# A change to a kernel

A Trainium2 kernel in raw Bass. Each change is traced through the code before it is run; then its result is given, and at the end why.

## The inputs

From the reference program:

~~~python
D_MODEL = 1024
BATCH = 1
SEQ = 512
DEPTH = 2
N_MIXERS = 2
N_RET_LAYERS = (DEPTH + 1) // 2
N_DIFF_LAYERS = DEPTH // 2
RMS_EPS = 1e-6
RET_HEADS = 4
RET_DK = D_MODEL // RET_HEADS
RET_DV = 2 * RET_DK
RET_CHUNK = 128
ROPE_BASE = 10000.0
RET_IN = 2 * RET_HEADS * RET_DK + 2 * RET_HEADS * RET_DV
DIFF_HEADS = 8
DIFF_DH = D_MODEL // (2 * DIFF_HEADS)
DIFF_DV = 2 * DIFF_DH
DIFF_IN = 4 * DIFF_HEADS * DIFF_DH + DIFF_HEADS * DIFF_DV
Q_BLOCK = 128
NEG_BIG = -1e30
REL_BUCKETS = 32
REL_MAX_EXACT = REL_BUCKETS // 2
REL_MAX_DIST = 128
D_FF = -(-8 * D_MODEL // (3 * 256)) * 256
kernel_name = "hybrid_retention_diffattn_sandwich"
_drawn_inputs = setup_inputs
def setup_inputs(seed: int = 0) -> dict:
    key = jax.random.key(seed)
    ks = jax.random.split(key, 12)
    f32 = jnp.float32
    nrm = jax.random.normal
    return {
        "x": nrm(ks[0], (BATCH, SEQ, D_MODEL), f32),
        "norm_gains": 1.0 + 0.05 * nrm(ks[1], (DEPTH, 4, D_MODEL), f32),
        "ret_w_in": nrm(ks[2], (N_RET_LAYERS, D_MODEL, RET_IN), f32) * D_MODEL ** -0.5,
        "ret_w_out": nrm(ks[3], (N_RET_LAYERS, RET_HEADS * RET_DV, D_MODEL), f32)
                     * (RET_HEADS * RET_DV) ** -0.5,
        "diff_w_in": nrm(ks[4], (N_DIFF_LAYERS, D_MODEL, DIFF_IN), f32) * D_MODEL ** -0.5,
        "diff_w_out": nrm(ks[5], (N_DIFF_LAYERS, DIFF_HEADS * DIFF_DV, D_MODEL), f32)
                      * (DIFF_HEADS * DIFF_DV) ** -0.5,
        "diff_lambda": 0.1 * nrm(ks[6], (N_DIFF_LAYERS, 4, DIFF_DH), f32),
        "diff_subln": 1.0 + 0.05 * nrm(ks[7], (N_DIFF_LAYERS, DIFF_DV), f32),
        "rel_bias_table": 0.5 * nrm(ks[8], (REL_BUCKETS, DIFF_HEADS), f32),
        "ffn_w_gate": nrm(ks[9], (DEPTH, D_MODEL, D_FF), f32) * D_MODEL ** -0.5,
        "ffn_w_up": nrm(ks[10], (DEPTH, D_MODEL, D_FF), f32) * D_MODEL ** -0.5,
        "ffn_w_down": nrm(ks[11], (DEPTH, D_FF, D_MODEL), f32) * D_FF ** -0.5,
    }
def setup_inputs(seed=0):
    import zlib
    import numpy as np
    out = dict(_drawn_inputs(seed))
    spreads = {}
    factors = {}
    for name, (base, spread) in spreads.items():
        noise = np.random.default_rng([zlib.crc32(name.encode()), seed]).standard_normal(out[name].shape)
        drawn = base * np.exp(spread * noise) if base else spread * noise
        out[name] = __import__('jax').numpy.asarray(drawn.astype(out[name].dtype))
    for name, factor in factors.items():
        out[name] = (out[name] * factor).astype(out[name].dtype)
    return out
~~~

## The kernel

This version passes the check below. Parts that the changes do not touch are left out, as marked.

~~~python
from contextlib import ExitStack
import concourse.bass as bass
import numpy as np
from concourse import mybir
F32 = mybir.dt.float32
F32R = mybir.dt.float32r
BF16 = mybir.dt.bfloat16
ACT = mybir.ActivationFunctionType
ALU = mybir.AluOpType
AX_X = mybir.AxisListType.X
P = 128
S = 512
D = 1024
ST = S // P
KT = D // P
EPS = 1e-6
BANK = 512
# ... lines 18 to 30 left out
UNIT = 2048
HALF = UNIT // 2
# ... lines 33 to 53 left out
PRIME = 2
# ... lines 55 to 79 left out
RET_RAW = [dict(B11=0, B21=1, Q=2, K=3, B12=2, B22=3), dict(Q=0, K=2, B11=3, B12=1, B22=0, B21=2),
# ... lines 81 to 86 left out
OUT_SLOT = dict(T3=0, T2=1, B11=2, T1=0, B21=1, B22=2, T4=0)
# ... lines 88 to 92 left out
def unit(h, f):
    return RET_UNITS.index((h, f))
def seventh(l, n):
    return l * len(SEVEN) + n - PLAIN + 1
def build(nc, A, out):
# ... lines 98 to 100 left out
    with ExitStack() as ctx:
        def sb(name, shape, dt=F32, within=ctx):
            return within.enter_context(nc.sbuf_tensor(name, shape, dt))
        def sem(name):
            return ctx.enter_context(nc.semaphore(name))
# ... lines 106 to 108 left out
        h_hi = sb("h_hi", [P, KT, S], F32R)
        h_lo = sb("h_lo", [P, KT, S], F32R)
# ... lines 111 to 115 left out
        g_pre = sb("g_pre", [P, D])
# ... lines 117 to 128 left out
        with ExitStack() as one:
            cs = sb("cs", [P, 2, S], within=one)
        g_post = sb("g_post", [P, D])
        with ExitStack() as ret:
            with ExitStack() as sums:
                ret_early = sb("ret_early", [P, 4, HALF], within=sums)
            gated = sb("gated", [P, ST, RET_DV], within=ret)
            in_hi = sb("in_hi", [P, PACKED], F32R, ret)
            in_lo = sb("in_lo", [P, PACKED], F32R, ret)
            decay = sb("decay", [P, S], within=ret)
            qk_hi = sb("qk_hi", [P, 4, S], F32R, ret)
            qk_lo = sb("qk_lo", [P, 4, S], F32R, ret)
            rv_hi = sb("rv_hi", [P, ST, RET_DV], F32R, ret)
            s3_hi = sb("s3_hi", [P, HALF], F32R, ret)
            sb("under_spare_acts", [P, 2 * UNIT + 6 * HALF], within=ret)
            with ExitStack() as sums:
                rv_sum = sb("rv_sum", [P, ST, RET_DV], within=sums)
# ... lines 146 to 152 stand in the diff
            sil = sb("sil", [P, 2, S], within=ffn)
            spare_hi = sb("spare_hi", [P, UNIT], F32R, ffn)
            spare_lo = sb("spare_lo", [P, UNIT], F32R, ffn)
            act_hi = [sb(f"act_hi{i}", [P, 2, S], F32R, ffn) for i in range(3)]
            with ExitStack() as sums:
                act_sum = [sb(f"act_sum{i}", [P, 2, S], within=sums) for i in range(3)]
            act_lo = [sb(f"act_lo{i}", [P, 2, S], F32R, ffn) for i in range(3)]
            with ExitStack() as sums:
                down_sum = sb("down_sum", [P, 2, HALF], within=sums)
            t4_hi = sb("t4_hi", [P, HALF], F32R, ffn)
            t4_lo = sb("t4_lo", [P, HALF], F32R, ffn)
            mix = sb("mix", [P, 2, BANK], within=ffn)
        with ExitStack() as diff:
            oT = sb("oT", [P, KT, S], within=diff)
# ... lines 167 to 171 left out
            o_n = [sb(f"o_n{j}", [P, S], within=diff) for j in range(GROUP)]
            nbias = [sb(f"nbias{j}", [P, S], within=diff) for j in range(GROUP)]
            sb("under_spare", [P, 2 * UNIT], within=diff)
            aT_hi = sb("aT_hi", [P, PACKED], F32R, diff)
            aT_lo = sb("aT_lo", [P, PACKED], F32R, diff)
            lg0 = sb("lg0", [P, 2, PACKED], within=diff)
# ... lines 178 to 182 left out
        ps = ctx.enter_context(nc.psum_tensor("ps", [P, 8 * BANK], F32))
        def bank(b, n=1):
            return ps[:, b * BANK:(b + n) * BANK]
# ... lines 186 to 193 left out
        w_hi_made = sem("w_hi_made")
        w_split = sem("w_split")
# ... lines 196 to 200 left out
        first_turned = sem("first_turned")
        first_h_hi = sem("first_h_hi")
        first_h_split = sem("first_h_split")
        zeros_made = sem("zeros_made")
        ones_made = sem("ones_made")
# ... lines 206 to 208 left out
        first_hi_made = sem("first_hi_made")
        first_split = sem("first_split")
# ... lines 211 to 215 left out
        gpre_in = sem("gpre_in")
# ... lines 217 to 259 left out
        ret_in = [sem(f"ret_in{i}") for i in range(4)]
# ... lines 261 to 340 left out
        def turned_rows(c, t):
            b = 2 * (t % 2) if c == 0 else 2 * t
            return bank(b, 2).rearrange("p (k s) -> p k s", k=KT)
        def v_rows(t, last=False):
            b = 7 if last and t >= 2 else v_bank[t // 2]
# ... lines 346 to 351 stand in the diff
            return (w_hi[slot][:], w_lo[slot][:]) if slot < 2 else (spare_hi[:], spare_lo[:])
        def quarter(ap):
            return ap.rearrange("p (k n) -> p k n", k=4)
        flat_tmp = tmp[:].rearrange("p a d -> p (a d)")
        p1 = flat_tmp[:, 2 * D:2 * D + BANK]
        c12 = flat_tmp[:, 2 * D + BANK:3 * D]
        u2, u4 = mix[:, 0, :], mix[:, 1, :]
        sil1 = sil[:, 0, :]
        t4_sum = g_pre[:]
# ... lines 361 to 364 left out
        def form(l, f):
# ... lines 366 to 369 left out
            return tuple(w[:, half * HALF:(half + 1) * HALF] for w in weight_parts(slot))
        def piece(l, n, f):
            at = (4 * (n - PLAIN) + BLOCKS.index(f)) % 6
            if at < 2:
                return flat_tmp[:, at * HALF:(at + 1) * HALF]
            slot = (GU_U[l] + at // 2 - 1) % 2
            return raw[slot][:, at % 2 * HALF:(at % 2 + 1) * HALF]
# ... lines 377 to 404 left out
        def ret_raw(h, f):
            i = RET_RAW[h][f]
            return raw[1 - i][:] if i < 2 else x[:, 2 * i - 4:2 * i - 2, :].rearrange("p a d -> p (a d)")
        def ret_sum(h, f):
            return ret_raw(h, {"T1": "B11", "T2": "B11", "T3": "B12", "T4": "B21"}[f])
        def ret_count(h, f):
            same = [n for n in RET_LOADS[:RET_LOADS.index((h, f)) + 1] if RET_RAW[n[0]][n[1]] == RET_RAW[h][f]]
            return 16 * len(same)
        def ret_parts(h, f):
            return weight_parts(unit(h, f) % 3)
# ... lines 415 to 502 left out
        def _(sp):
            def load(u, slot, src):
                sp.wait_ge(w_split, u - 1 + PRIME)
# ... lines 506 to 510 left out
            def load_ret(h, f):
# ... lines 512 to 516 left out
                elif (h, f) == (0, "B12"):
                    sp.wait_ge(w_split, unit(0, "Q") + 1 + PRIME)
                elif (h, f) == (0, "B22"):
                    sp.wait_ge(w_split, unit(0, "K") + 1 + PRIME)
                elif h:
                    g, old = {"Q": (h - 1, "T2"), "K": (h - 1, "T3"), "B11": (h - 1, "B22"), "B12": (h - 1, "T4"),
                              "B22": (h, "Q"), "B21": (h, "K")}[f]
                    sp.wait_ge(w_split, unit(g, old) + 1 + PRIME)
# ... lines 525 to 532 left out
                if (h, f) == (0, "B11"):
                    sp.dma_start(dst[:, 0:2, :], src[:, 0:2, :]).then_inc(first_in, 16)
                    load_row(1)
                    sp.dma_start(dst[:, 2:4, :], src[:, 2:4, :]).then_inc(ret_in[0], 16)
                    return
                sp.dma_start(dst, src).then_inc(ret_in[RET_RAW[h][f]], 16)
# ... lines 539 to 541 left out
            def load_out(f):
                k, n0 = 4 * (f[1] == "2"), BANK * (f[2] == "2")
                sp.dma_start(quarter(out_whole(f)), close_w[0][:, k:k + 4, n0:n0 + BANK]).then_inc(loaded(f)[0], 16)
# ... lines 545 to 555 left out
            def first_closing():
                u0 = CLOSERS[0][0]
                last = RET_HEADS - 1
                sp.wait_ge(w_split, unit(last, "T2") + 1 + PRIME)
                sp.wait_ge(ret_t_made, RET_SUMS.at(0, last, "T4"))
                load_out("B11")
                sp.wait_ge(w_split, unit(last, "T3") + 1 + PRIME)
                load_out("B12")
                sp.wait_ge(w_split, unit(last, "B22") + 1 + PRIME)
# ... lines 565 to 568 left out
                sp.wait_ge(w_split, unit(last, "T4") + 1 + PRIME)
                load_y(1, turned_heads(1))
                sp.wait_ge(w_used, unit(last, "T4") + 1 + PRIME)
# ... lines 572 to 580 left out
                sp.dma_start(g_pre[:], spread(A["norm_gains"][0][2], D)).then_inc(gpre_in, 16)
# ... lines 582 to 590 left out
            def closing(c):
# ... lines 592 to 606 left out
                if c < 3:
                    nxt = A["norm_gains"][(c + 1) // 2][2 * ((c + 1) % 2)]
                    sp.dma_start(g_pre[:], spread(nxt, D)).then_inc(gpre_in, 16)
# ... lines 610 to 625 left out
            def load_piece(l, n, f):
# ... lines 627 to 630 left out
                elif p < 6:
                    sp.wait_ge(w_split, GU_U[l] + p // 2 + 2 + PRIME)
# ... lines 633 to 680 left out
            for half in range(2):
                cols = slice(half * D // 2, (half + 1) * D // 2)
                sp.wait_ge(x_added, 4 * ST + half)
                sp.dma_start(out[0, S - P:S, cols], x[:, ST - 1, cols]).then_inc(out_done, 16)
# ... lines 685 to 691 stand in the diff
            def rsqrt(mean_sq, ms_sem, ms_n, out_ap, done, cols):
                nc.gpsimd.tensor_tensor(out_ap, mean_sq, eps[:, 0:cols], ALU.add).then_inc(ms_sem, 1)
                pool.wait_ge(ms_sem, ms_n)
                nc.gpsimd.tensor_tensor(out_ap, out_ap, expo[:, 0:cols], ALU.pow).then_inc(done, 1)
# ... lines 696 to 739 left out
            high, rest = weight_parts(u % 2)
            pool.wait_ge(w_hi_made, u + 1)
# ... lines 742 to 748 left out
        def _(act):
            act.dma_start(g_pre[0:1, :], A["norm_gains"][0][0:1, :]).then_inc(gpre_in, 16)
# ... lines 751 to 755 left out
            def prep(u, slot, high=None, used=None, size=UNIT):
                act.wait_ge(w_used, (u - 1 if used is None else used) + PRIME)
                act.wait_ge(raw_in[slot], 8 * (u - RETO_U - slot) + 16)
                high = w_hi[slot][:] if high is None else high
                nc.scalar.activation(high, raw[slot][:, 0:size], ACT.Copy).then_inc(w_hi_made, 1)
            def mean_square(src, col, done, before):
                for s, count in before:
                    if isinstance(count, int) and count == 0:
                        continue
                    act.wait_ge(s, count)
                n = src.shape[-1]
                nc.scalar.activation(junk[:, 0:n], src, ACT.Square, scale=n ** -0.5, accum_out=ssq[:, col:col + 1]).then_inc(done, 1)
            def pre_square(c, t):
# ... lines 769 to 772 left out
                before = [(pre_ssq, ST * c + t)]
# ... lines 774 to 776 left out
            def pre_high(c, t):
                act.wait_ge(pre_turned, ST * c + t + 1)
                nc.scalar.activation(h_hi[:, :, t * P:(t + 1) * P],
                                     turned_rows(c, t), ACT.Copy).then_inc(h_hi_made, 1)
            def post_square(c, t):
# ... lines 782 to 785 left out
                before = [(post_ssq, ST * c + t)]
# ... lines 787 to 789 left out
            def boundary(c):
                nxt = CLOSERS[c][0] + CLOSERS[c][1]
                if c == 3:
# ... lines 793 to 795 left out
                    for half, (done, count, col) in enumerate(((half_done, 1, 12),
                                                               (w_used, CLOSERS[3][0] + CLOSERS[3][1] + PRIME, 3))):
                        act.wait_ge(done, count)
# ... lines 799 to 816 left out
            def a_high(c, i, slot):
# ... lines 818 to 824 left out
                nc.scalar.activation(act_parts[slot][0][:], src, ACT.Copy).then_inc(a_hi_made, 1)
            def down_high(l, f):
# ... lines 827 to 837 left out
                nc.scalar.activation(weight_parts(down_slot(l, f))[0], down_whole(f), ACT.Copy).then_inc(dn_hi, 1)
# ... lines 839 to 843 left out
                nc.scalar.activation(down_act(l, f)[0], down_left(LEFT[f]), ACT.Copy).then_inc(dn_hi, 1)
            def keep_rows(l):
                for t in range(ST):
# ... lines 847 to 850 left out
                    nc.scalar.activation(kept_row(t), bank(2 * t, 2), ACT.Copy).then_inc(dn_copied, 1)
# ... lines 852 to 873 left out
            def out_high(f):
# ... lines 875 to 878 left out
                else:
                    act.wait_ge(w_used, unit(last, {"T3": "T3", "T2": "B22", "B11": "T4"}[f]) + 1 + PRIME)
# ... lines 881 to 884 left out
                nc.scalar.activation(weight_parts(OUT_SLOT[f])[0], out_whole(f), ACT.Copy).then_inc(out_hi_made, 1)
            def out_left_high(f):
# ... lines 887 to 890 left out
                else:
                    act.wait_ge(w_used, unit(last, {"T3": "T1", "T2": "T2", "B11": "B22"}[f]) + 1 + PRIME)
# ... lines 893 to 896 left out
                nc.scalar.activation(out_act(f)[0], out_left(LEFT[f]), ACT.Copy).then_inc(out_hi_made, 1)
            def out_by_seven():
# ... lines 899 to 911 left out
                nc.scalar.activation(spare_hi[:], down_raw[:, 2, :], ACT.Copy).then_inc(w_hi_made, 1)
# ... lines 913 to 943 left out
            def form_high(l, n, f):
                if n > PLAIN:
                    act.wait_ge(form_used, USED.at(l, n - 1, f))
                else:
                    done = {"B11": 3, "T2": 3, "T1": 4, "T3": 4, "B21": 2, "B22": 2, "T4": 0}[f]
                    act.wait_ge(w_used, GU_U[l] + done + PRIME)
# ... lines 950 to 955 left out
                nc.scalar.activation(form(l, f)[0], src, ACT.Copy).then_inc(form_hi_made, 1)
            def left_high(l, f):
# ... lines 958 to 960 left out
                nc.scalar.activation(left(f)[0], left_sum(f), ACT.Copy).then_inc(s_hi_made, 1)
# ... lines 962 to 966 left out
            def copy_p1(l, n):
# ... lines 968 to 970 left out
                nc.scalar.activation(p1, bank(quarter_bank(n, "a")), ACT.Copy).then_inc(p1_copied, 1)
# ... lines 972 to 981 left out
            def gate_up(l):
# ... lines 983 to 995 left out
                for n in SEVEN:
# ... lines 997 to 1009 left out
                        prep(DN_U[l], first)
                        a_high(2 * l + 1, 0, first)
                    first_silu(l, n)
# ... lines 1013 to 1018 stand in the diff
                nc.scalar.activation(w_hi[0][:, cols], ret_raw(0, "B11")[:, cols], ACT.Copy).then_inc(done, 1)
            def first_h_high(half, turned, done):
                act.wait_ge(turned, 1)
                nc.scalar.activation(h_hi[:, 4 * half:4 * half + 4, 0:P], turned_rows(0, 0)[:, 4 * half:4 * half + 4, :],
                                     ACT.Copy).then_inc(done, 1)
            act.wait_ge(first_in, 16)
            first_w_high(0, first_hi_made)
            first_h_high(0, first_turned, first_h_hi)
            first_w_high(1, first_hi_made)
            pre_square(0, 1)
            act.wait_ge(ret_in[0], 16)
            first_w_high(2, first_hi_made)
            first_w_high(3, w_hi_made)
            first_h_high(1, pre_turned, h_hi_made)
            def whole_row(t):
                act.wait_ge(h_split, t + 1)
                a1 = ret_early[:, 0:2, :].rearrange("p a (k n) -> p (a k) n", k=4)
                nc.scalar.activation(a1[:, :, t * P:(t + 1) * P], turned_rows(0, t), ACT.Copy).then_inc(a_whole, 1)
            pre_square(0, 2)
            def second_high(half, turned, done):
# ... lines 1039 to 1045 stand in the diff
                    act.wait_ge(w_used, u - 2 + PRIME)
                if f[0] == "T":
                    act.wait_ge(ret_t_made, RET_SUMS.at(0, h, f))
                    src = ret_sum(h, f)
                else:
                    act.wait_ge(ret_in[RET_RAW[h][f]], ret_count(h, f))
                    src = ret_raw(h, f)
                nc.scalar.activation(ret_parts(h, f)[0], src, ACT.Copy).then_inc(w_hi_made, 1)
            def ret_left_high(f):
                act.wait_ge(s_made, RET_S_SUMS.at(0, 0, f))
                nc.scalar.activation(ret_left(f)[0], ret_left_sum(f), ACT.Copy).then_inc(s_hi_made, 1)
            def qk_high(h, j):
# ... lines 1058 to 1060 left out
                nc.scalar.activation(qk_hi[:, 2 * j:2 * j + 2, :], tmp[:, 0, :].rearrange("p (a s) -> p a s", a=2),
                                     ACT.Copy).then_inc(qk_hi_made, 1)
            def copy_first(h, t):
                if h or t:
                    act.wait_ge(w_used, unit(h, "B11") + 1 + PRIME)
                else:
                    act.wait_ge(first_row, 1)
                if h:
                    act.wait_ge(ret_mm, ST * h)
                nc.scalar.activation(rv_sum[:, t, :], bank(ret_banks(h, "a") + t), ACT.Copy).then_inc(ret_p1_copied, 1)
            def inner_high(h):
                act.wait_ge(inner_first, h + 1)
                act.wait_ge(inner_rest, h + 1)
                nc.scalar.activation(in_hi[:], flat_tmp[:, 0:PACKED], ACT.Copy).then_inc(inner_hi_made, 1)
            def v_rows_high(h, half):
                for t in (2 * half, 2 * half + 1):
                    if half == 0:
                        act.wait_ge(w_used, unit(h, "B21") + 1 + PRIME)
# ... lines 1079 to 1082 left out
                    nc.scalar.activation(rv_hi[:, t, :], src, ACT.Copy).then_inc(rv_hi_made, 1)
# ... lines 1084 to 1090 left out
            def store_y(h):
# ... lines 1092 to 1094 left out
                for t in range(ST):
# ... lines 1096 to 1098 left out
                    nc.scalar.activation(staged(t), bank(turned_y(h, t)).rearrange("p (a s) -> p a s", a=4),
                                         ACT.Copy).then_inc(yT_made, 1)
                    if (h, t) == (RET_HEADS - 1, 1):
                        out_high("T1")
                for half in range(2):
# ... lines 1104 to 1114 stand in the diff
            unit_high(0, "Q")
            act.dma_start(lam_tile, spread(A["diff_lambda"][0][0], 4 * DIFF_DH)).then_inc(lam_in, 16)
            act.dma_start(subg[:, 0:1], A["diff_subln"].rearrange("a (d b) -> (a d) b", b=1)).then_inc(lam_in, 16)
            pre_high(0, 3)
            act.wait_ge(bias_mm, 1)
            nc.scalar.activation(tmp[0:DIFF_HEADS, 1, 0:640], ps[0:DIFF_HEADS, 6 * BANK:6 * BANK + 640], ACT.Copy).then_inc(bias_cp, 1)
            act.wait_ge(h_split, ST)
            for t in range(2):
                act_op = nc.scalar.activation(ret_left_sum("A22")[:, :, t * P:(t + 1) * P], later_row(t, 4), ACT.Copy)
# ... lines 1124 to 1126 left out
            unit_high(0, "K")
# ... lines 1128 to 1132 left out
            unit_high(0, "T1")
            ret_left_high("S2")
            qk_high(0, 0)
            unit_high(0, "T2")
            unit_high(0, "T3")
# ... lines 1138 to 1193 left out
            def q_high(j, b):
                nc.scalar.activation(q_hi[:, j, :], bank(b), ACT.Copy, scale=-(DIFF_DH ** -0.5)).then_inc(q_hi_made, 1)
            def k_high(j, b):
                nc.scalar.activation(k_hi[:, j, :], bank(b), ACT.Copy).then_inc(k_hi_made, 1)
            def v_high(half, last=False):
                nc.scalar.activation(v_parts[:, 2 * half:2 * half + 2, :, 0, :], two_rows(half, last), ACT.Copy).then_inc(v_hi_made, 1)
# ... lines 1200 to 1205 left out
            def aT_high(head):
                act.wait_ge(a_turned, head + 1)
                nc.scalar.activation(aT_hi[:], turned_maps, ACT.Copy).then_inc(aT_hi_made, 1)
# ... lines 1209 to 1282 left out
        def _(dve):
            nc.vector.memset(zeros[:], 0.0).then_inc(zeros_made, 1)
            nc.vector.memset(rel[BUCKETS:BUCKETS + 1, :], MASKED).then_inc(set_up, 1)
            dve.sem_inc(w_split, PRIME)
# ... lines 1287 to 1289 left out
            def low(out_ap, whole, high, done):
                nc.vector.tensor_tensor(out_ap, whole, high.bitcast(F32), ALU.subtract).then_inc(done, 1)
            def prep(u, slot, place=None):
                high, rest = weight_parts(slot if place is None else place)
                dve.wait_ge(w_hi_made, u + 1)
                low(rest, raw[slot][:], high, w_split)
            def pre_scale(c, t):
                dve.wait_ge(pre_rstd, ST * c + t + 1)
                if t == 0 and c:
                    dve.wait_ge(gpre_in, 16 * (c + 1))
# ... lines 1300 to 1307 left out
                if (c, t) == (0, 0):
                    dve.wait_ge(g_spread, 1)
                    for half, done in enumerate((first_scaled, pre_scaled)):
                        cols = slice(half * BANK, (half + 1) * BANK)
                        nc.vector.scalar_tensor_tensor(out=tmp[:, 2, cols], in0=x[:, 0, cols], scalar=rstd[:, 4:5],
                                                       in1=bank(6 + half), op0=ALU.mult, op1=ALU.mult).then_inc(done, 1)
# ... lines 1314 to 1378 left out
            def a_low(c, i, slot):
                dve.wait_ge(a_hi_made, CLOSER_BASE[c] + i + 1)
                high, rest = act_parts[slot]
# ... lines 1382 to 1408 left out
            def down_low(l, f):
                dve.wait_ge(dn_hi, DOWN_SPLIT.at(l, 0, f))
                high, rest = weight_parts(down_slot(l, f))
                low(rest, down_whole(f), high, dn_split)
                dve.wait_ge(dn_hi, DOWN_SPLIT.at(l, 0, LEFT[f]))
                high, rest = down_act(l, f)
# ... lines 1415 to 1469 left out
            def out_add(f, a, b, op):
# ... lines 1471 to 1477 left out
                elif f != "S3":
                    dve.wait_ge(w_used, unit(RET_HEADS - 1, "T4") + 1 + PRIME)
# ... lines 1480 to 1498 left out
                    nc.vector.tensor_tensor(raw[0][:], out_whole("B21"), raw[0][:], ALU.subtract).then_inc(ret_t_made, 1)
            def out_low(f):
                dve.wait_ge(out_hi_made, OUT_PARTS.at(0, 0, f))
                high, rest = weight_parts(OUT_SLOT[f])
                low(rest, out_whole(f), high, out_split)
            def out_left_low(f):
                dve.wait_ge(out_hi_made, OUT_PARTS.at(0, 0, LEFT[f]))
                high, rest = out_act(f)
                low(rest, out_left(LEFT[f]), high, out_split)
            def out_by_seven():
# ... lines 1509 to 1518 left out
                for t in range(2):
                    made = nc.vector.tensor_tensor(out_u2[:, t, :], out_bank("b", t), out_p1[:, t, :], ALU.add)
                made.then_inc(ret_u2_made, 1)
# ... lines 1522 to 1525 left out
                for t in range(2):
                    made = nc.vector.tensor_tensor(out_u4[:, t, :], out_bank("c", t), out_u2[:, t, :], ALU.add)
                made.then_inc(ret_u4_made, 1)
                dve.wait_ge(ret_u4_made, RET_HEADS + 1)
                used("T3")
                for t in range(2):
                    made = nc.vector.tensor_tensor(out_bank("b", t), out_bank("d", t), out_u4[:, t, :], ALU.add)
                made.then_inc(ret_c22_made, 1)
# ... lines 1534 to 1536 left out
                for t in range(2):
                    made = nc.vector.tensor_tensor(out_bank("c", t), out_bank("c", t), out_u2[:, t, :], ALU.add)
                made.then_inc(ret_c12_made, 1)
                dve.wait_ge(w_hi_made, RETO_U + 1)
# ... lines 1541 to 1543 left out
                for t in range(2):
                    made = nc.vector.tensor_tensor(out_bank("d", t), out_bank("d", t), out_u2[:, t, :], ALU.add)
                made.then_inc(ret_c21_made, 1)
# ... lines 1547 to 1633 left out
            def gate_up(l):
# ... lines 1635 to 1657 left out
                for n in SEVEN:
# ... lines 1659 to 1681 left out
                        weight_sum(l, n + 1, "T3")
                    else:
                        a_low(2 * l + 1, 0, u % 2)
                    make_c12(l, n)
# ... lines 1686 to 1691 stand in the diff
                dve.wait_ge(made, count)
                cols = slice(k * BANK, (k + 1) * BANK)
                low(w_lo[0][:, cols], first[:, cols], w_hi[0][:, cols], done)
            def first_h_low(half, made, done):
                dve.wait_ge(made, 1)
                ks = slice(4 * half, 4 * half + 4)
                low(h_lo[:, ks, 0:P], turned_rows(0, 0)[:, ks, :], h_hi[:, ks, 0:P], done)
            def second_scale(half, done):
                cols = slice(half * BANK, (half + 1) * BANK)
                nc.vector.scalar_tensor_tensor(out=scaled_row(0, 1)[:, cols], in0=x[:, 1, cols], scalar=rstd[:, 5:6],
                                               in1=bank(6 + half), op0=ALU.mult, op1=ALU.mult).then_inc(done, 1)
            def second_low(half, made, done):
# ... lines 1704 to 1718 stand in the diff
                dve.wait_ge(w_hi_made, unit(h, f) + 1)
                low(lo, ret_sum(h, f) if f[0] == "T" else ret_raw(h, f), hi, w_split)
            def ret_t(h, f):
                a, b = {"T1": ("B12", "B11"), "T2": ("B22", "T1"), "T4": ("B21", "T2"), "T3": ("B22", "B12")}[f]
                for n in (a, b):
                    if n[0] == "T":
                        dve.wait_ge(ret_t_made, RET_SUMS.at(0, h, n))
                    else:
                        dve.wait_ge(ret_in[RET_RAW[h][n]], ret_count(h, n))
# ... lines 1728 to 1730 left out
                else:
                    dve.wait_ge(w_split, unit(h, over[f]) + 1 + PRIME)
                whole = [ret_sum(h, n) if n[0] == "T" else ret_raw(h, n) for n in (a, b)]
                nc.vector.tensor_tensor(ret_sum(h, f), *whole, ALU.subtract).then_inc(ret_t_made, 1)
            def ret_add(f):
                if f == "S1":
                    dve.wait_ge(a22_copied, 1)
                    for t in range(2):
                        at = slice(t * P, (t + 1) * P)
                        made = nc.vector.tensor_tensor(ret_left_sum("S1")[:, :, at], later_row(t, 0),
                                                       ret_left_sum("A22")[:, :, at], ALU.add)
                    made.then_inc(s_made, 1)
                elif f == "S3":
                    dve.wait_ge(a_whole, 2)
                    for t in range(2):
                        at = slice(t * P, (t + 1) * P)
                        made = nc.vector.tensor_tensor(ret_left_sum("S3")[:, :, at], ret_left_sum("A11")[:, :, at],
                                                       later_row(t, 0), ALU.subtract)
                    made.then_inc(s_made, 1)
# ... lines 1750 to 1760 left out
            def rotate(h, j):
                dve.wait_ge(w_used, unit(h, "QK"[j]) + 1 + PRIME)
# ... lines 1763 to 1794 left out
            def ret_u2(h):
                dve.wait_ge(ret_p1_copied, 2 * h + 2)
                dve.wait_ge(w_used, unit(h, "T2") + 1 + PRIME)
# ... lines 1798 to 1805 left out
            def ret_c22(h):
                dve.wait_ge(ret_u4_made, h + 1)
                dve.wait_ge(w_used, unit(h, "T3") + 1 + PRIME)
                nc.vector.tensor_tensor(gated[:, 2:4, :], pair(ret_banks(h, "b")), gated[:, 2:4, :],
                                        ALU.add).then_inc(ret_c22_made, 1)
            def ret_c12(h):
                dve.wait_ge(w_used, unit(h, "B22") + 1 + PRIME)
                nc.vector.tensor_tensor(gated[:, 0:2, :], pair(ret_banks(h, "c")), rv_sum[:, 2:4, :],
                                        ALU.add).then_inc(ret_c12_made, 1)
            def ret_c21(h):
                dve.wait_ge(ret_c12_made, h + 1)
                dve.wait_ge(w_used, unit(h, "T4") + 1 + PRIME)
                nc.vector.tensor_tensor(rv_sum[:, 2:4, :], pair(ret_banks(h, "b")), rv_sum[:, 2:4, :],
                                        ALU.add).then_inc(ret_c21_made, 1)
            def v_rows_low(h, half):
                for t in (2 * half, 2 * half + 1):
                    dve.wait_ge(rv_hi_made, ST * h + t + 1)
                    low(rv_lo[:, t, :], rv_sum[:, t, :] if half else bank(ret_banks(h, "a") + t), rv_hi[:, t, :], rv_split)
            def gate_rows(h):
                dve.wait_ge(ret_rstd, h + 1)
                dve.wait_ge(gate_made, 2 * h + 2)
# ... lines 1827 to 1834 stand in the diff
            unit_low(0, "Q")
            pre_low(0, 3)
            dve.wait_ge(lam_in, 32)
            lt = tmp[:, 1, 640:640 + 4 * DIFF_DH]
# ... lines 1839 to 1845 left out
            unit_low(0, "K")
# ... lines 1847 to 1856 left out
            unit_low(0, "T1")
# ... lines 1858 to 1988 left out
            def prep_v(u):
                for j, at in enumerate((slice(0, HALF), slice(HALF, UNIT))):
                    dve.wait_ge(w_hi_made, u + j + 1)
# ... lines 1992 to 2031 left out
            dve.wait_ge(w_hi_made, DIFFO_U + 2)
# ... lines 2033 to 2050 left out
        def _(pe):
# ... lines 2052 to 2063 left out
            def columns(u, slot, banks):
                pe.wait_ge(w_split, u + 1 + PRIME)
# ... lines 2066 to 2077 left out
            def ret_rows(u, slot, half, before=None, row_sem=None):
                pe.wait_ge(w_split, u + 1 + PRIME)
# ... lines 2080 to 2095 left out
            def turn_second(half, scaled, count, turned):
                pe.wait_ge(scaled, count)
# ... lines 2098 to 2110 left out
            def ready(c, i):
                pe.wait_ge(w_split, CLOSERS[c][0] + i + 1 + PRIME)
# ... lines 2113 to 2186 left out
            def after_closing(c):
                u = CLOSERS[c][0] + CLOSERS[c][1]
                for half in range(2):
                    cols = slice(half * 256, half * 256 + 256)
                    pe.wait_ge(h_split, ST * (c + 1) + 2 * half + 2)
                    for j in range(2):
                        pe.wait_ge(w_split, u + j + 1 + PRIME)
# ... lines 2194 to 2214 left out
            def gate_up(l):
# ... lines 2216 to 2218 left out
                for n in SEVEN:
                    before = seventh(l, n) - 2
                    if n < PLAIN + 2:
                        pe.wait_ge(hid_made, PLAIN * l + n)
                    else:
                        pe.wait_ge(sil1_made, before)
                    product(l, n, "B11", "a", True, True)
                    if n >= PLAIN + 2:
                        pe.wait_ge(u2_made, before)
                    product(l, n, "T2", "b", True, True)
                    if n >= PLAIN + 2:
                        pe.wait_ge(c12_made, before)
                    product(l, n, "T1", "c", True, True)
                    if n >= PLAIN + 2:
                        pe.wait_ge(c21_made, before)
# ... lines 2234 to 2238 left out
                    pe.wait_ge(c22_made, seventh(l, n))
                    product(l, n, "T4", "d", False, True)
            def warm_up(n):
# ... lines 2242 to 2254 stand in the diff
                pe.wait_ge(scaled, 1)
                for k in range(4 * half, 4 * half + 4):
                    mm = nc.tensor.transpose(rows[:, k, :], tmp[:, 2, k * P:(k + 1) * P], ident[:])
                mm.then_inc(turned, 1)
            warm_up(2)
            def product_rows(h, f, name, t, start, before=None):
                wh, wl = (quarter(w) for w in ret_parts(h, f))
                a_hi, a_lo = ret_left(LEFT[f])
                at = slice(t * P, (t + 1) * P)
                for k in range(4):
                    if before:
                        before(k)
                    mm = three(bank(ret_banks(h, name) + t), a_hi[:, k, at], a_lo[:, k, at], wh[:, k, :], wl[:, k, :],
                               start and k == 0, k == 3, shared=True)
                return mm
            def left_product(h, f, name, start):
                pe.wait_ge(w_split, unit(h, f) + 1 + PRIME)
                if h == 0 and LEFT[f][0] == "S":
                    pe.wait_ge(s_split, RET_S.at(0, 0, LEFT[f]))
                product_rows(h, f, name, 0, start)
                product_rows(h, f, name, 1, start).then_inc(w_used, 1)
            def scores_in(h, first):
                b = ret_banks(h, "inner")
                for m in ((0, 1, 3) if first else (2,)):
                    n = (ST - m) * P
                    at = {0: 0, 1: 512, 3: 896, 2: 0}[m]
                    for d in range(2):
                        ks = slice(m * P, (m + 1) * P)
                        mm = three(bank(b, 2)[:, at:at + n], qk_hi[:, 2 + d, ks], qk_lo[:, 2 + d, ks],
                                   qk_hi[:, d, m * P:S], qk_lo[:, d, m * P:S], d == 0, d == 1)
# ... lines 2285 to 2299 left out
                        mm = nc.tensor.transpose(bank(b)[:, a * P:(a + 1) * P], gated[:, t, a * P:(a + 1) * P], ident[:])
                    mm.then_inc(y_turned, 1)
            def first_rows(k):
# ... lines 2303 to 2322 stand in the diff
            for at, n in ((0, BANK), (BANK, 640 - BANK)):
                mm = nc.tensor.matmul(ps[0:DIFF_HEADS, 6 * BANK + at:6 * BANK + at + n], rel[:],
                                      tmp[0:BUCKETS + 1, 0, at:at + n], start=True, stop=True)
            mm.then_inc(bias_mm, 1)
            pe.wait_ge(ret_p1_copied, 2)
            product_rows(0, "B21", "a", 1, False).then_inc(w_used, 1)
            pe.wait_ge(h_split, ST)
            pe.wait_ge(bias_cp, 1)
            columns(unit(0, "Q"), unit(0, "Q") % 3, (6, 7))
            pe.wait_ge(s_made, RET_S_SUMS.at(0, 0, "S3"))
            columns(unit(0, "K"), unit(0, "K") % 3, (0, 1))
# ... lines 2334 to 2384 left out
            def first_closing():
# ... lines 2386 to 2392 left out
                out_product("B11", "a", True, before=lambda t: pe.wait_ge(yT_made, ST * h + 2 * t + 1))
# ... lines 2394 to 2464 left out
            with pe.Fori(0, GROUPS - 1) as g:
# ... lines 2466 to 2470 left out
                pe.wait_ge(w_split, u + 2 + PRIME)
# ... lines 2472 to 2475 left out
                pe.wait_ge(w_split, u + 3 + PRIME)
# ... lines 2477 to 2483 left out
                pe.wait_ge(w_split, u + 4 + PRIME)
# ... lines 2485 to 2496 left out
            pe.wait_ge(w_split, u + 2 + PRIME)
# ... lines 2498 to 2540 left out
    half = RET_DK // 2
# ... lines 2542 to 2573 left out
~~~

## The check

Each version is built for the chip and then run in the instruction-level simulator with its race detector on. The run must end, and the outputs must be finite and agree with the reference within bounds. A version can fail by a data race, a semaphore race, a deadlock, NaN or inf, wrong values, a read of memory that it has not written, or a refusal by the build. The simulator fills memory that was never written with NaN and refuses most reads of bytes that still belong to an earlier tile. The race detector takes semaphore waits and drains, with what follows from them, as order. Queue order serves between TensorE's matmuls and transposes, except in the row-tile case below; on another engine it does not order a compute instruction's write after an earlier compute instruction's read, whatever the distance. It also counts as data races, when nothing orders them, two engines on one PSUM bank and 32-partition quadrant, reads included; two matmuls from different row tiles of one tiling mode into one bank and quadrant; and two Pool instructions in which different Q7 cores both read or both write the same 16 partitions, the cores being counted from each operand's start partition. A wait on an engine's compute instruction covers its earlier compute instructions. Most reads of SBUF or PSUM bytes last written under another tensor's name are refused, padding included.

## Change 1, to the kernel above

~~~diff
--- before.py
+++ after.py
@@ -146,7 +146,7 @@
                 s3_sum = sb("s3_sum", [P, HALF], within=sums)
             rv_lo = sb("rv_lo", [P, ST, RET_DV], F32R, ret)
             s3_lo = sb("s3_lo", [P, HALF], F32R, ret)
-            ones = sb("ones", [1, P], within=ret)
+            ones = sb("ones", [1, P], F32R, ret)
             zeros = sb("zeros", [P, S], BF16, ret)
         with ExitStack() as ffn:
             hidden = sb("hidden", [P, FT, S], within=ffn)
@@ -346,6 +346,8 @@
             return bank(b)[:, 256 * (t % 2):256 * (t % 2) + 256]
         def two_rows(half, last=False):
             return bank(7 if last and half else v_bank[half]).rearrange("p (t j n) -> p t j n", t=2, j=GROUP)
+        def first_gain(half):
+            return qk_hi[0:1, half, :], qk_lo[0:1, half, :]
         def spread(src, n):
             return bass.AP(tensor=src.tensor, offset=src.offset, ap=[[0, P], [1, n]])
         def weight_parts(slot):
@@ -685,7 +687,7 @@
             sp.wait_ge(out_done, 16 * (ST + 1))
         @block.gpsimd
         def _(pool):
-            nc.gpsimd.memset(ones[:], 1.0).then_inc(ones_made, 1)
+            nc.gpsimd.memset(ones[:].bitcast(F32), 1.0).then_inc(ones_made, 1)
             nc.gpsimd.memset(expo[:], -0.5).then_inc(set_up, 1)
             nc.gpsimd.memset(eps[:], EPS).then_inc(set_up, 1)
             pool.wait_ge(set_up, 3)
@@ -1013,6 +1015,9 @@
                     if more:
                         for f in ("T3", "B21", "B22"):
                             form_high(l, n + 1, f)
+            act.wait_ge(gpre_in, 16)
+            for half in range(2):
+                nc.scalar.activation(first_gain(half)[0], g_pre[0:1, half * BANK:(half + 1) * BANK], ACT.Copy).then_inc(first_hi_made, 1)
             pre_square(0, 0)
             def first_w_high(k, done):
                 cols = slice(k * BANK, (k + 1) * BANK)
@@ -1039,7 +1044,9 @@
                 act.wait_ge(turned, 2)
                 nc.scalar.activation(h_hi[:, 4 * half:4 * half + 4, P:2 * P], turned_rows(0, 1)[:, 4 * half:4 * half + 4, :],
                                      ACT.Copy).then_inc(done, 1)
-            second_high(0, first_turned, first_h_hi)
+            act.wait_ge(first_turned, 2)
+            for ks in (slice(0, 2), slice(2, 4)):
+                nc.scalar.activation(h_hi[:, ks, P:2 * P], turned_rows(0, 1)[:, ks, :], ACT.Copy).then_inc(first_h_hi, 1)
             def unit_high(h, f):
                 u = unit(h, f)
                 if u >= 3:
@@ -1104,11 +1111,13 @@
                     act.wait_ge(yT_made, ST * h + 2 * half + 2)
                     for t in (2 * half, 2 * half + 1):
                         act.dma_start(y_rows[:, 4 * h:4 * h + 4, t * P:(t + 1) * P], staged(t)).then_inc(y_stored, 16)
-            unit_high(0, "B21")
+            act.wait_ge(ret_in[RET_RAW[0]["B21"]], ret_count(0, "B21"))
+            for at, done in ((slice(0, HALF), first_hi_made), (slice(HALF, UNIT), w_hi_made)):
+                nc.scalar.activation(ret_parts(0, "B21")[0][:, at], ret_raw(0, "B21")[:, at], ACT.Copy).then_inc(done, 1)
+            whole_row(0)
             second_high(1, pre_turned, h_hi_made)
-            whole_row(0)
+            copy_first(0, 0)
             pre_square(0, 3)
-            copy_first(0, 0)
             pre_high(0, 2)
             whole_row(1)
             copy_first(0, 1)
@@ -1686,6 +1695,11 @@
                     if more:
                         form_low(l, n + 1, "T3")
                     first_hidden(l, n)
+            dve.wait_ge(gpre_in, 16)
+            for half in range(2):
+                dve.wait_ge(first_hi_made, half + 1)
+                high, rest = first_gain(half)
+                low(rest, g_pre[0:1, half * BANK:(half + 1) * BANK], high, first_split)
             pre_scale(0, 0)
             first = ret_raw(0, "B11")
             def first_w_low(k, made, count, done):
@@ -1704,15 +1718,17 @@
                 dve.wait_ge(made, 2)
                 ks = slice(4 * half, 4 * half + 4)
                 low(h_lo[:, ks, P:2 * P], turned_rows(0, 1)[:, ks, :], h_hi[:, ks, P:2 * P], done)
-            first_w_low(0, first_hi_made, 1, first_split)
+            first_w_low(0, first_hi_made, 3, first_split)
             first_h_low(0, first_h_hi, first_h_split)
-            first_w_low(1, first_hi_made, 2, first_split)
-            first_w_low(2, first_hi_made, 3, first_split)
+            first_w_low(1, first_hi_made, 4, first_split)
+            first_w_low(2, first_hi_made, 5, first_split)
             dve.wait_ge(pre_rstd, 2)
             second_scale(0, first_scaled)
             first_w_low(3, w_hi_made, 1, w_split)
             first_h_low(1, h_hi_made, h_split)
-            second_low(0, first_h_hi, first_h_split)
+            for ks, count in ((slice(0, 2), 2), (slice(2, 4), 3)):
+                dve.wait_ge(first_h_hi, count)
+                low(h_lo[:, ks, P:2 * P], turned_rows(0, 1)[:, ks, :], h_hi[:, ks, P:2 * P], first_h_split)
             second_scale(1, pre_scaled)
             def unit_low(h, f):
                 hi, lo = ret_parts(h, f)
@@ -1827,8 +1843,13 @@
                 for t in range(ST):
                     nc.vector.scalar_tensor_tensor(out=gated[:, t, :], in0=bank(t), scalar=rstd[:, 8 + t:9 + t],
                                                    in1=gated[:, t, :], op0=ALU.mult, op1=ALU.mult).then_inc(y_made, 1)
+            def b21_low(at, made, count, done):
+                dve.wait_ge(made, count)
+                high, rest = ret_parts(0, "B21")
+                low(rest[:, at], ret_raw(0, "B21")[:, at], high[:, at], done)
             pre_scale(0, 2)
-            unit_low(0, "B21")
+            b21_low(slice(0, HALF), first_hi_made, 6, first_split)
+            b21_low(slice(HALF, UNIT), w_hi_made, unit(0, "B21") + 1, w_split)
             second_low(1, h_hi_made, h_split)
             pre_scale(0, 3)
             pre_low(0, 2)
@@ -2242,13 +2263,15 @@
                 for _ in range(n):
                     nc.tensor.matmul(bank(3), zeros[:, 0:P], zeros[:], start=True, stop=True)
             pe.wait_ge(zeros_made, 1)
-            warm_up(4)
-            pe.wait_ge(gpre_in, 16)
+            warm_up(9)
             pe.wait_ge(ones_made, 1)
             for half in range(2):
-                mm = nc.tensor.matmul(bank(6 + half), ones[:], g_pre[0:1, half * BANK:(half + 1) * BANK], start=True, stop=True)
+                high, rest = first_gain(half)
+                pe.wait_ge(first_split, half + 1)
+                nc.tensor.matmul(bank(6 + half), ones[:], high, start=True, stop=False)
+                mm = nc.tensor.matmul(bank(6 + half), ones[:], rest, start=False, stop=True)
             mm.then_inc(g_spread, 1)
-            warm_up(3)
+            warm_up(4)
             pe.wait_ge(const_in, 16)
             rows = turned_rows(0, 0)
             for half, (scaled, turned) in enumerate(((first_scaled, first_turned), (pre_scaled, pre_turned))):
@@ -2303,20 +2326,28 @@
                 if k == 0:
                     pe.wait_ge(first_h_split, 1)
                 if k < 3:
-                    pe.wait_ge(first_split, k + 1)
+                    if k == 2:
+                        warm_up(2)
+                    pe.wait_ge(first_split, k + 3)
                 else:
                     turn_second(0, first_scaled, 2, first_turned)
                     pe.wait_ge(w_split, 1 + PRIME)
             def second_row(k):
+                if k == 0:
+                    pe.wait_ge(first_h_split, 2)
                 if k == 2:
+                    pe.wait_ge(first_h_split, 3)
                     turn_second(1, pre_scaled, 2, pre_turned)
             product_rows(0, "B11", "a", 0, True, before=first_rows).then_inc(first_row, 1)
-            pe.wait_ge(first_h_split, 2)
             product_rows(0, "B11", "a", 1, True, before=second_row).then_inc(w_used, 1)
             turn_rows(0, 2)
             pe.wait_ge(ret_p1_copied, 1)
-            pe.wait_ge(w_split, unit(0, "B21") + 1 + PRIME)
-            product_rows(0, "B21", "a", 0, False)
+            def b21_halves(k):
+                if k == 0:
+                    pe.wait_ge(first_split, 6)
+                if k == 2:
+                    pe.wait_ge(w_split, unit(0, "B21") + 1 + PRIME)
+            product_rows(0, "B21", "a", 0, False, before=b21_halves)
             turn_rows(0, 3)
             pe.wait_ge(rel_in, 32)
             pe.wait_ge(set_up, 3)
~~~

### Trace

1. The diff, hunk by hunk.
- H1: `ones` becomes F32R, shape [1, 128].
- H2: `first_gain(half)` names `qk_hi[0:1, half, :]` and `qk_lo[0:1, half, :]`, each [1, 512] F32R.
- H3: Pool memsets `ones` through `.bitcast(F32)`; `ones_made` +1.
- H4: ACT waits `gpre_in` 16, copies two halves of `g_pre[0:1]` into `qk_hi`; `first_hi_made` +1 each.
- H5: `second_high(0, ...)` becomes two copies, ks 0:2 and 2:4; `first_h_hi` +1 each.
- H6: the B21 high copy is split (`first_hi_made`, then `w_hi_made`); `whole_row(0)` moves before `second_high(1, ...)`; `copy_first(0, 0)` moves before `pre_square(0, 3)`.
- H7: DVE gain lows into `qk_lo`; `first_split` +1 each.
- H8: `first_w_low` counts become 3, 4, 5; `second_low(0, ...)` is split; `first_h_split` +1 each.
- H9: `b21_low` in two halves (`first_split`, `w_split`).
- H10: PE warm-ups 9 and 4 into bank 3; two F32R matmuls per half into banks 6, 7.
- H11: PE waits renumbered; `warm_up(2)` at k = 2; `b21_halves`.

2. Semaphore counts. `first_hi_made`: gains 1, 2; `first_w_high(0..2)` 3, 4, 5; B21 first half 6. DVE waits 1, 2, 3, 4, 5, 6 match. `first_split`: gain lows 1, 2; `first_w_low(0..2)` 3, 4, 5; B21 low 6. PE waits `half + 1` = 1, 2, `k + 3` = 3, 4, 5, and 6. `first_h_hi`: 1, then 2, 3; DVE waits 1, 2, 3. `first_h_split`: 1, 2, 3; PE waits 1, 2 (k = 0, covering h slices 0:2), 3 (k = 2, covering 2:4). Each semaphore has one incrementing engine. `w_hi_made` and `w_split` still get one increment for B21. `gpre_in`: the next increment is an SP load in `first_closing`, behind `w_used` of the last head, so only the first DMA can meet 16. The counts agree.

3. Dropped waits of `unit_high(0, "B21")`. The `w_used` wait applies for `u >= 3`. DVE waits `w_hi_made >= unit(0, "B21") + 1`; ACT's increments before it are `first_w_high(3)` = 1, so B21 makes 2 and the unit is 1. Nothing was dropped; the `ret_in` wait is kept. PE at k = 0, 1 reads `quarter` slices 0, 1 = columns 0:1024 = `slice(0, HALF)`, covered by `first_split` 6, which follows `first_hi_made` 6; k = 2, 3 read 1024:2048 behind `w_split` 4.

4. Gain path. ACT writes `qk_hi[0, half]`, DVE reads it after `first_hi_made`, PE after `first_split`. These bytes are written under the same names before the reads. The later write by `qk_high(0, 0)` follows `whole_row(0)`'s `h_split` 1 wait, whose chain runs `first_h_low(1)`, `pre_scale(0, 0)` and `dve.wait_ge(g_spread, 1)`, so the PE reads are complete. The DVE writes of `qk_lo` come after the same `g_spread` wait. Later `g_pre` overwrites also follow `g_spread`, which implies both new readers finished. Is the alias with `cs` a hazard? `cs` starts where `g_post` starts, 4096 bytes each, before `qk_hi`; no overlap. Accumulation flags: start then stop per bank, banks 6 and 7 distinct.

5. F32R legality of `ones`. Both matmul operands are F32R on partition 0. The bytes are written by `nc.gpsimd.memset(ones[:].bitcast(F32), 1.0)`, an F32-typed write into an F32R tensor that a matmul then reads, whereas every other printed F32R operand is produced through an F32R output. Whether the build refuses an unrounded producer, the Trainium skill does not say. The value 1.0 is exact in either type. This stays a build risk without a printed line to confirm it.

6. `whole_row(0)` moved earlier on ACT. It waits `h_split >= 1` and reads `turned_rows(0, 0)`: b = 0, banks 0 and 1. DVE's readers of those banks are `first_h_low(0)` and `first_h_low(1)`, both covered by `h_split` 1. The next PE write there is `turn_rows(0, 2)`, whose body is left out; moving the read earlier leaves `a_whole` = 1 as its marker. Can it deadlock? `h_split` 1 needs `h_hi_made` 1 from `first_h_high(1)`, earlier on ACT. No cycle.

7. The split copy of `turned_rows(0, 1)`: b = 2·(1 % 2) = 2, banks 2 and 3, 1024 columns as k = 8 by s = 128. Slices k 0:4 are columns 0:512 = bank 2; k 4:8 are bank 3. So ks 0:2 and ks 2:4 both lie in bank 2, all 128 partitions. ACT issues copy A (ks 0:2, `first_h_hi` 2) and copy B (ks 2:4, `first_h_hi` 3) back to back with only `first_turned` 2 before them. DVE waits `first_h_hi >= 2`, then reads `turned_rows(0, 1)[:, 0:2, :]` in bank 2. Is that DVE read ordered against ACT's copy B? DVE's wait 2 covers copy A only. Its other earlier waits are `gpre_in` 16, `g_spread` 1, `w_hi_made` 1, `h_hi_made` 1, `first_hi_made` 5 and `pre_rstd` 2, all from work before copy B. ACT's copy B waits on nothing from DVE. The wait for 3 comes only after the first low. The Trainium skill, "PSUM — Partial Sum Buffer", states that ScalarE and VectorE on one bank and quadrant collide even as two reads at disjoint columns, and the check counts this as a data race. The passing code avoided it, since DVE waited for the whole half. The suspicion holds: unordered ACT read and DVE read of bank 2.

8. `warm_up(2)` at k = 2 writes bank 3 with `start=True`, inside the open group in bank `ret_banks(0, "a")`. That function is left out. Banks 0 and 1 hold a turned row, 2 and 3 are where the next one goes, and 6, 7 hold the gains at that time, which points to 4 and 5, so the group's bits are untouched. Bank 3 is next written by `turn_second(1, ...)`, a later PE instruction in queue order, and is read only after `pre_turned` 2.

9. `copy_first(0, 0)` before `pre_square(0, 3)`: it waits `first_row` 1, which PE raises before `second_row`, and `second_high(1)` already waited `pre_turned` 2, later still. PE needs `ret_p1_copied` 1 after `turn_rows(0, 2)`; unchanged. The waits in `pre_square` are left out; a delay of it adds no cycle from the printed lines.

10. Removed `pe.wait_ge(first_h_split, 2)`. Row 1 k = 0, 1 read h slices 0:2 at columns 128:256 behind count 2, and k = 2, 3 behind count 3, assuming `ret_left("A11")` is the first four slices, as the old single wait on half 0 implies. `turn_second(1)` writes bank 3 after count 3, with ACT's two copies and DVE's two lows of bank 2 done.

11. Weighing. Counts, gain path and B21 split close. The F32-typed memset of `ones` could be refused at build, which would come first, but no printed line or skill page establishes it. The bank 2 conflict of step 7 lacks any ordering on every schedule and follows from printed lines. The forecast is a data race on PSUM bank 2 between ACT's ks 2:4 copy and DVE's ks 0:2 low.

Verdict before the run: it fails with a data race (chance of passing: 4 in 100).

### Result

The version failed with a data race.

~~~text
PsumBankConflict: PSUM bank conflict (core 0): DVE READ(ps) and the earlier Activation READ(ps) both use PSUM bank 2, partitions 0-31, and nothing orders them: the earlier instruction is Activation instruction #17 and engine DVE is only synchronized with Activation instructions through #16.
Prior Instruction I-737 : ACT Activation out=[dt.float32r@h_hi_set+1152:[[4096, 128], [512, 2], [1, 128]]] in=[dt.float32@ps_set+1280:[[4096, 128], [1, 256]], 0, 1, 0] func=ActivationFunctionType.Copy  update:S[first_h_hi]++1
Current Instruction I-2320 : DVE TensorTensor wait:S[first_h_hi]>=2 out=[dt.float32r@h_lo_set+128:[[4096, 128], [512, 2], [1, 128]]] in=[dt.float32@ps_set+1024:[[4096, 128], [1, 256]], dt.float32@h_hi_set+128:[[4096, 128], [512, 2], [1, 128]]] op=AluOpType.subtract  update:S[first_h_split]++1
~~~

## Trying a fix

Step 7 found this fault. Prior I-737 is ACT's `ks` 2:4 copy, `ps_set+1280`, Activation #17. Current I-2320 is DVE's `ks` 0:2 subtract, `ps_set+1024`. Its `first_h_hi` wait for 2 reaches only #16. That wait must count 3; both split loops can stay.

~~~diff
--- before.py
+++ after.py
@@ -1727,5 +1727,5 @@
             first_w_low(3, w_hi_made, 1, w_split)
             first_h_low(1, h_hi_made, h_split)
-            for ks, count in ((slice(0, 2), 2), (slice(2, 4), 3)):
+            for ks, count in ((slice(0, 2), 3), (slice(2, 4), 3)):
                 dve.wait_ge(first_h_hi, count)
                 low(h_lo[:, ks, P:2 * P], turned_rows(0, 1)[:, ks, :], h_hi[:, ks, P:2 * P], first_h_split)
~~~

Both DVE reads of bank 2 now follow both ACT copies. The ACT copies need only `first_turned` 2, so the stronger wait closes no cycle, and `first_h_split` still reaches 2 and then 3 for PE. No bytes or increments change. The moved `whole_row(0)` and `copy_first(0, 0)` rest partly on left-out bodies, likely ordered against PE. A later fault hidden behind this one is the main risk. Chance of passing: 87 in 100.

The patched version passed the check.

The run confirms the patch, though the patched version was not run on a chip. It cures the fault: DVE reads bank 2 only after both ACT copies. It gives up the overlap of DVE's `ks` 0:2 low with ACT's second copy. "must count 3" is too strong: ACT could wait for `first_h_split` 2 between its copies. The forecast guessed at left-out bodies behind `whole_row(0)` and `copy_first(0, 0)`; no run tested those moves alone.

## Why change 1 failed

The deciding rule comes from the message and from the Trainium skill, "PSUM — Partial Sum Buffer": two engines may not use one bank and quadrant at once, even as two reads of disjoint columns. Before the change, one ACT copy took all of the half, and `second_low` waited for it. A chip would be harmed when the reads overlap: that page reports a `PSUM_COLLISION` error and wrong data for colliding readers (not run here).

The trace in hindsight. The forecast before the first run was right, and step 7 decided it. The result settles step 5's doubt: the build accepted the `.bitcast(F32)` memset of `ones`, and the patched version keeps it. The patched version also keeps the gain path, the B21 split, the reordering, `warm_up(2)` and both split loops. Several steps rested on left-out lines or inference: step 3 (unit of B21 inferred as 1), step 6 (`turn_rows`), step 8 (banks 4 and 5 guessed for `ret_banks`), step 9 (`pre_square`) and step 10 (`ret_left`).

To carry over. When a ScalarE read of PSUM is split into pieces so that VectorE can start on the first piece, work out the bank and quadrant of each piece. If they share one, order every ScalarE piece against every VectorE read there, most simply by making VectorE wait for the last ScalarE piece, even though both engines only read disjoint columns. The same rule holds between any two of TensorE, ScalarE and VectorE, for writes as well as reads.
